# A change to a kernel

A Trainium2 kernel in raw Bass. Each change is traced through the code before it is run; then its result is given, and at the end why.

## The inputs

From the reference program:

~~~python
D_MODEL = 1024
BATCH = 1
SEQ = 1024
DEPTH = 1
DEC_BATCH = 1
DEC_SEQ = 32
PAST_LEN = 512
CHUNK = 64
N_META = 16
D_RG = 1024
N_RG_HEADS = 16
RG_HEAD_DIM = D_RG // N_RG_HEADS
RG_CONV = 4
RG_C = 8.0
D_CV = 1024
CV_CONV = 31
D_MIX = D_RG + D_CV
D_IN = 2 * D_RG + 3 * D_CV
EPS = 1e-6
kernel_name = 'hymba_rglru_conformer_stream_step'
_drawn_inputs = setup_inputs
def setup_inputs(seed: int = 0) -> dict:
    key = jax.random.key(seed)
    ks = jax.random.split(key, 24)
    f32 = jnp.float32
    nrm = lambda k, s, sc: jax.random.normal(k, s, f32) * sc
    u = jax.random.uniform(ks[12], (DEPTH, D_RG), f32, 0.9, 0.999)
    a0 = u ** (1.0 / RG_C)
    lam = jnp.log(a0) - jnp.log1p(-a0)
    return {
        'x_prompt': nrm(ks[0], (BATCH, SEQ, D_MODEL), 1.0),
        'x_sample': nrm(ks[1], (DEC_BATCH, DEC_SEQ, D_MODEL), 1.0),
        'state_rg_h': nrm(ks[2], (DEPTH, DEC_BATCH, D_RG), 0.5),
        'state_rg_conv': nrm(ks[3], (DEPTH, DEC_BATCH, RG_CONV - 1, D_RG), 1.0),
        'state_cv_conv': nrm(ks[4], (DEPTH, DEC_BATCH, CV_CONV - 1, D_CV), 0.5),
        'meta_tokens': nrm(ks[5], (N_META, D_MODEL), 1.0),
        'pre_norm_g': 1.0 + nrm(ks[6], (DEPTH, D_MODEL), 0.02),
        'w_in': nrm(ks[7], (DEPTH, D_MODEL, D_IN), D_MODEL ** -0.5),
        'rg_conv_w': nrm(ks[8], (DEPTH, RG_CONV, D_RG), RG_CONV ** -0.5),
        'rg_conv_b': nrm(ks[9], (DEPTH, D_RG), 0.02),
        'rg_wa': nrm(ks[10], (DEPTH, N_RG_HEADS, RG_HEAD_DIM, RG_HEAD_DIM), RG_HEAD_DIM ** -0.5),
        'rg_ba': nrm(ks[11], (DEPTH, D_RG), 0.02),
        'rg_wx': nrm(ks[13], (DEPTH, N_RG_HEADS, RG_HEAD_DIM, RG_HEAD_DIM), RG_HEAD_DIM ** -0.5),
        'rg_bx': nrm(ks[14], (DEPTH, D_RG), 0.02),
        'rg_lambda': lam,
        'cv_conv_w': nrm(ks[15], (DEPTH, CV_CONV, D_CV), CV_CONV ** -0.5),
        'cv_conv_b': nrm(ks[16], (DEPTH, D_CV), 0.02),
        'cv_ln_g': 1.0 + nrm(ks[17], (DEPTH, D_CV), 0.02),
        'cv_ln_b': nrm(ks[18], (DEPTH, D_CV), 0.02),
        'cv_w_pw2': nrm(ks[19], (DEPTH, D_CV, D_CV), D_CV ** -0.5),
        'cv_b_pw2': nrm(ks[20], (DEPTH, D_CV), 0.02),
        'w_out': nrm(ks[21], (DEPTH, D_MIX, D_MODEL), D_MIX ** -0.5),
        'post_norm_g': 1.0 + nrm(ks[22], (DEPTH, D_MODEL), 0.02),
    }
def setup_inputs(seed=0):
    import zlib
    import numpy as np
    out = dict(_drawn_inputs(seed))
    spreads = {}
    factors = {'rg_ba': 8.0,
     'rg_bx': 8.0,
     'cv_conv_b': 2.737,
     'cv_ln_g': 4.788,
     'cv_ln_b': 5.623,
     'cv_b_pw2': 3.459,
     'post_norm_g': 3.99}
    for name, (base, spread) in spreads.items():
        noise = np.random.default_rng([zlib.crc32(name.encode()), seed]).standard_normal(out[name].shape)
        drawn = base * np.exp(spread * noise) if base else spread * noise
        out[name] = __import__('jax').numpy.asarray(drawn.astype(out[name].dtype))
    for name, factor in factors.items():
        out[name] = (out[name] * factor).astype(out[name].dtype)
    return out
~~~

## The kernel

This version passes the check below. Parts that the changes do not touch are left out, as marked.

~~~python
from contextlib import ExitStack
import numpy as np
import concourse.bass as bass
from concourse import mybir
from concourse.alu_op_type import AluOpType as ALU
F32 = mybir.dt.float32
F32R = mybir.dt.float32r
ACT = mybir.ActivationFunctionType
P = 128
D = 1024
KT = D // P
META, SEQ, DEC = 16, 1024, 32
T = META + SEQ + DEC
TO = SEQ + DEC
EPS = 1e-6
XCH = [(0, 358), (358, 358), (716, 356)]
OCH = 352
assert sum(n for _, n in XCH) == T and 3 * OCH == TO
# ... lines 19 to 22 left out
R_CH = R_LEN // 3
# ... lines 24 to 28 left out
V_SAMPLE_IN = CPAD + META + SEQ + CPAD
V_IN = V_SAMPLE_IN + DEC
C_LEN = SEQ + CPAD + DEC
C_SAMPLE = SEQ + CPAD
C_CH = C_LEN // 3
assert 3 * C_CH == C_LEN and META + C_LEN + CPAD == V_IN
P_CW, P_RW, P_RB, P_BA, P_BX, P_LAM, P_CB, P_LG, P_LB, P_B2, P_PG, P_H0, P_RS, P_CS = (
    0, 31, 35, 36, 37, 38, 39, 40, 41, 42, 43, 44, 45, 48)
PAR = P_CS + CPAD
Q_CW, Q_BA, Q_BX, Q_SP, Q_NSP = PAR, PAR + CW, PAR + CW + 1, PAR + CW + 2, PAR + CW + 3
PARQ = Q_NSP + 1
O_HP, O_HS, O_RP, O_RS, O_CP, O_CS = 0, 1, 2, 5, 8, 38
NOUT = O_CS + CPAD
# ... lines 42 to 49 left out
X_BANK = [0, 2, 6]
LAST_BANK = {"x": [0, 1, 2], "gc": [3, 4, 0], "gr": [0, 7, 3]}
LAST_GATE2_BANK = (3, 4)
MEAN_BANK, VAR_BANK = 1, 4
PW_BANK = [4, 0]
# ... lines 55 to 57 left out
LATE_PW, LATE_OUT = 0, KT
SQ_TILES = [0, 1, 2, 3, 4, 6]
SQ_SLOT = {0: 0, 1: 1, 2: 2, 3: 3, 4: 0, 6: 1, 7: 2}
HI_ACT, HI_DVE = [0, 1, 2, 4, 5, 7], [3, 6]
LO_POOL, LO_DVE = [1, 4, 6], [0, 2, 3, 5, 7]
DER_STEPS = 22
# ... lines 64 to 70 stand in the diff
          y_prompt, y_sample, rg_h_p, rg_c_p, cv_c_p, rg_h_s, rg_c_s, cv_c_s):
    top = [(nc.sbuf_base + 31) // 32 * 32]
    def take(nbytes):
        at = top[0]
        top[0] = at + (nbytes + 31) // 32 * 32
        assert top[0] <= nc.sbuf_usable_end, (top[0], nc.sbuf_usable_end)
        return at
    def at(name, shape, dt, offset):
        return nc.alloc_sbuf_tensor_at(name, [P] + shape, dt, offset=offset)
    def new(name, shape, dt=F32):
        return at(name, shape, dt, take(4 * int(np.prod(shape))))
    act_hi_at = top[0]
    act_hi = new("act_hi", [KT, T], F32R)
    act_lo = new("act_lo", [KT, T], F32R)
    conv_at = take(4 * KT * C_LEN)
    conv_out = at("conv_out", [KT, C_LEN], F32, conv_at)
    yc_lo = at("yc_lo", [KT, C_LEN], F32R, conv_at)
    wstage_at = take(2 * 4 * D)
    wstage = at("wstage", [2, KT, P], F32, wstage_at)
    w_hi = new("w_hi", [2, KT, P], F32R)
    w_lo = new("w_lo", [2, KT, P], F32R)
    w2_at = take(2 * 4 * D)
    w2_hi = at("w2_hi", [KT, P], F32R, w2_at)
    w2_lo = at("w2_lo", [KT, P], F32R, w2_at + 4 * D)
    par = new("par", [KT, PARQ])
    ident = new("ident", [P])
    mean_w = new("mean_w", [P])
    eps_col = new("eps_col", [1])
    WHI = [w_hi[:, 0], w_hi[:, 1], w2_hi[:, :, :]]
    WLO = [w_lo[:, 0], w_lo[:, 1], w2_lo[:, :, :]]
# ... lines 101 to 136 left out
    tanh_g = put("tanh_g", [T])
    cv_in = put("cv_in", [2, V_IN])
    csum = put("csum", [C_LEN])
    assert 4 * D <= 4 * R_LEN
    par_rows = at("par_rows", [D], F32, arena)
    put2, spot = phase(cv_bufs)
    sqs = put2("sqs", [4, C_LEN])
    sq5 = at("sq5", [C_LEN], F32, w2_at)
    rstd_at = spot[0]
    rstd_b = put2("rstd_b", [C_LEN])
    silu_l = at("silu_l", [2, TO], F32, cv_bufs)
    state_rows = at("state_rows", [D], F32, rstd_at)
    assert arena + 4 * KT * TO <= cv_bufs
    yr = at("yr", [KT, TO], F32, arena)
    yr_lo = at("yr_lo", [KT, TO], F32R, arena)
    put3, _ = phase(arena + 4 * KT * TO)
    o_tok = put3("o_tok", [9, D])
    rs_o = put3("rs_o", [2, 9])
    put4, spot = phase(w2_at)
    o_c = put4("o_c", [2, YCH[0][1]])
# ... lines 157 to 164 stand in the diff
    yr_spill = nc.dram_tensor("yr_spill", [KT, P, TO], F32, kind="Internal").ap()
    ctx = ExitStack()
    with ctx:
        def sem(name):
            return ctx.enter_context(nc.semaphore(name))
        x_loaded = [sem(f"x_loaded{i}") for i in range(4)]
# ... lines 171 to 190 left out
        late_los = sem("late_los")
# ... lines 192 to 251 left out
        oproj = sem("oproj")
        half_done = sem("half_done")
        o_copied = sem("o_copied")
        o_sq = sem("o_sq")
        o_ssq = sem("o_ssq")
        ss_done = sem("ss_done")
        o_turned = sem("o_turned")
# ... lines 259 to 266 stand in the diff
        w_pw_v = cv_w_pw2.rearrange("d (k p) e -> p (d k) e", p=P)
        w_out_v = w_out.rearrange("d (h k p) e -> p (d h k) e", h=2, p=P)
        xp_v = x_prompt.rearrange("b t d -> (b t) d")
        xs_v = x_sample.rearrange("b t d -> (b t) d")
        first = P - META
        x_tiles = [[(0, meta_tokens, 0, META), (META, xp_v, 0, first)]]
        for t in range(1, 8):
            x_tiles.append([(0, xp_v, first + (t - 1) * P, P)])
        x_tiles.append([(0, xp_v, SEQ - META, META), (META, xs_v, 0, DEC)])
        x_rows = [P] * 8 + [META + DEC]
        NX = len(x_tiles)
        x_dmas = [len(t) for t in x_tiles]
# ... lines 279 to 286 stand in the diff
                   (P_RS, state_rg_conv[0, 0]), (P_CS, state_cv_conv[0, 0])]
        def hi_done(engine, k):
            if k in HI_DVE:
                engine.wait_ge(v_hi_dve, 2 * HI_DVE.index(k) + 2)
            else:
                engine.wait_ge(v_hi, 2 * HI_ACT.index(k) + 2)
        block = ctx.enter_context(nc.Block())
        @block.sync
        def _(sp):
            def load_x(t):
                for row, src, r0, n in x_tiles[t]:
                    if t >= 4:
                        sp.wait_ge(x_normed, t - 3)
                    sp.dma_start(x_in[row:row + n, t % 4, :], src[r0:r0 + n, :]).then_inc(x_loaded[t % 4], 16)
            def load_w(slot, src):
                sp.dma_start(wstage[:, slot], src).then_inc(w_loaded[slot], 16)
            def w_in_cols(s, c):
                return w_in_v[:, :, bass.ds(c * P + COLUMN[s] * D, P)]
# ... lines 305 to 307 left out
            sp.dma_start(g_bcast[:, :], pre_norm_g.broadcast_to([P, D])).then_inc(g_loaded, 16)
# ... lines 309 to 320 left out
            def loop_loads(c, fst=False, last=False):
# ... lines 322 to 333 left out
                if not fst:
                    sp.wait_ge(y_done, 2 * c)
                    after_reg_wait()
                    sp.dma_start(yr_spill[bass.ds(c - 1, 1)], y_rg[:, :]).then_inc(yr_out, 16)
# ... lines 338 to 342 left out
                sp.dma_start(silu_spill[bass.ds(c, 1)], silu_gc[:, :]).then_inc(sgc_out, 16)
# ... lines 344 to 359 left out
            sp.wait_ge(late_los, LATE_PW + 1)
            load_w(0, w_pw_v[:, :, 2 * P:3 * P])
            sp.wait_ge(late_los, LATE_PW + 2)
            load_w(1, w_pw_v[:, :, 3 * P:4 * P])
            with sp.Fori(0, 2) as p:
                for h in range(2):
                    sp.wait_ge(yc, p * 2 + h + 1)
                    after_reg_wait()
                    sp.dma_start(silu_l[:, h], silu_spill[bass.ds(p * 2 + h + 2, 1)])\
                        .then_inc(silu_loaded[h], 16)
                    sp.wait_ge(late_los, p * 2 + LATE_PW + 3 + h)
                    after_reg_wait()
                    load_w(h, w_pw_v[:, :, bass.ds(p * (2 * P) + (h + 4) * P, P)])
# ... lines 373 to 376 left out
            sp.dma_start(yr[:, :, :], yr_spill.rearrange("k p t -> p k t")).then_inc(yr_in, 16)
            for h in range(2):
                sp.wait_ge(yc, 4 + h + 1)
                sp.dma_start(silu_l[:, h], silu_spill[6 + h]).then_inc(silu_loaded[h], 16)
                sp.wait_ge(late_los, LATE_PW + 7 + h)
                load_w(h, w_out_v[:, (1 - h) * KT:(2 - h) * KT, 0:P])
            with sp.Fori(1, KT) as e:
                for h in range(2):
# ... lines 385 to 408 stand in the diff
            pool.memset(mean_w[:, :], 1.0 / D).then_inc(consts, 1)
            pool.memset(eps_col[:, :], EPS).then_inc(consts, 1)
            pool.memset(gate_h[:, :, :].bitcast(F32), 0.0).then_inc(consts, 1)
            pool.memset(gate_l[:, :, :].bitcast(F32), 0.0).then_inc(consts, 1)
            pool.wait_ge(consts, 5)
            pool.affine_select(out=ident[:, :], in_=ident[:, :], compare_op=ALU.not_equal, fill=1.0,
                               base=0, pattern=[[-1, P]], channel_multiplier=1).then_inc(consts, 1)
            TT = pool.tensor_tensor
            def take_wait():
                pool.sem_inc(pool_steps, 1)
            def w_lo_part(slot, stage, n):
                pool.wait_ge(w_his, n)
                TT(WLO[slot], wstage[:, stage], WHI[slot], ALU.subtract).then_inc(w_los, 1)
            def add_one(d):
                pool.wait_ge(g_read, 2 * d + 2)
                take_wait()
                pool.tensor_scalar(tanh_g[:, :], tanh_g[:, :], 1.0, None, ALU.add).then_inc(one_added, 1)
            def conv_input(d, b):
                pool.wait_ge(v_copied, 3 * d + 3)
                pool.wait_ge(one_added, d + 1)
                for lo, hi, src in ((CPAD, CPAD + META + SEQ, tanh_g[:, 0:META + SEQ]),
                                    (V_SAMPLE_IN, V_IN, tanh_g[:, META + SEQ:T])):
                    TT(cv_in[:, b, lo:hi], src, cv_in[:, b, lo:hi], ALU.mult).then_inc(glu_done, 1)
            def rg_low(c):
# ... lines 433 to 435 left out
                TT(rg_xl[:, :], rg_x[:, :], rg_xh[:, :], ALU.subtract).then_inc(rgxl, 1)
            def y_part(c, gr_reads=None):
                pool.wait_ge(h_done, 2 * c + 2)
                pool.wait_ge(gr_read, gr_reads or 2 * c + 2)
                TT(y_rg[:, 0:SEQ], rb[:, META:META + SEQ], y_rg[:, 0:SEQ], ALU.mult).then_inc(y_done, 1)
                TT(y_rg[:, SEQ:TO], rb[:, R_SAMPLE:R_SAMPLE + DEC], y_rg[:, SEQ:TO], ALU.mult)\
                    .then_inc(y_done, 1)
            def sum_channels(k):
# ... lines 444 to 447 left out
                TT(total, total, conv_out[:, bass.ds(k, 1), :], ALU.add).then_inc(csummed, 1)
            def tile(c, b, second=False, sums=True):
# ... lines 450 to 459 left out
                if second:
                    pool.wait_ge(conv_done, 2)
                    TT(csum[:, :], conv_out[:, 0, :], conv_out[:, 1, :], ALU.add).then_inc(csummed, 1)
                elif sums and not (isinstance(c, int) and c == 1):
                    sum_channels(c - 1)
            def load_par(rows):
                for row, src in rows:
                    pool.dma_start(par_rows[row:row + src.shape[0], :], src).then_inc(par_loaded, 16)
# ... lines 468 to 470 left out
            for m, w in enumerate((rg_wa, rg_wx)):
# ... lines 472 to 478 left out
            pool.memset(rg_in[:, R_SAMPLE_IN + DEC:R_IN + 1], 0.0).then_inc(pads, 1)
# ... lines 480 to 493 left out
            y_part(KT - 2)
            pool.wait_ge(proj, 3 * N_IN)
            for k in LO_POOL:
                hi_done(pool, k)
                TT(act_lo[:, k, 0:SEQ], conv_out[:, k, 0:SEQ], act_hi[:, k, 0:SEQ],
                   ALU.subtract).then_inc(v_lo[0], 1)
                TT(act_lo[:, k, SEQ:TO], conv_out[:, k, C_SAMPLE:C_LEN], act_hi[:, k, SEQ:TO],
                   ALU.subtract).then_inc(v_lo[0], 1)
            y_part(KT - 1, 2 * KT + 1)
            pool.wait_ge(st_rows, 2)
            for dst, row, n in ((rg_h_p[0], O_HP, 1), (rg_h_s[0], O_HS, 1), (rg_c_p[0, 0], O_RP, RPAD),
                                (rg_c_s[0, 0], O_RS, RPAD), (cv_c_p[0, 0], O_CP, CPAD),
# ... lines 506 to 516 stand in the diff
                pe.matmul(out, wh, xh, start=start, stop=False)
                pe.matmul(out, wh, xl, start=False, stop=False)
                return pe.matmul(out, wl, xh, start=False, stop=stop)
            def chunk(s, j, bank=None, between={}):
                bank = BANK[s][j] if bank is None else bank
                c0, n = (META + j * OCH, OCH) if s in ("gr", "gc") else XCH[j]
                w = WSLOT[s]
                for k in range(KT):
                    mm = product(ps[:, bank, 0:n], WHI[w][:, k], WLO[w][:, k],
                                 act_hi[:, k, c0:c0 + n], act_lo[:, k, c0:c0 + n], k == 0, k == KT - 1)
                    if k in between:
                        turn_x(between[k])
                mm.then_inc(proj, 1)
            def turn_x(t):
                rows = x_rows[t]
# ... lines 532 to 534 left out
                for k in range(KT):
                    mm = pe.transpose(ps[:, X_BANK[t % 3] + k // 4, k % 4 * P:k % 4 * P + rows],
                                      x_norm[0:rows, t % 2, k * P:(k + 1) * P], ident[0:rows, 0:rows])
                mm.then_inc(x_turned, 1)
            def gate_chunk(j, banks):
                for m, bank in enumerate(banks):
                    mm = product(ps[:, bank, 0:R_CH], gate_h[:, m], gate_l[:, m],
                                 rg_xh[:, j * R_CH:(j + 1) * R_CH], rg_xl[:, j * R_CH:(j + 1) * R_CH],
                                 True, True)
                    mm.then_inc(gates, 1)
# ... lines 545 to 606 left out
            for k in range(KT):
                mm = pe.transpose(ps[:, 7 * (k // 4), k % 4 * P:k % 4 * P + PAR],
# ... lines 609 to 637 left out
            for j in range(3):
                mm = pe.matmul(ps[:, MEAN_BANK + j, 0:C_CH], mean_w[:, :], csum[:, j * C_CH:(j + 1) * C_CH],
                               start=True, stop=True)
            mm.then_inc(mean_done, 1)
            chunk("gr", 1, LAST_BANK["gr"][1])
            for k in SQ_TILES:
# ... lines 644 to 647 left out
                for j in range(3):
                    mm = pe.matmul(ps[:, VAR_BANK + j, 0:C_CH], mean_w[:, :], sqs[:, SQ_SLOT[k], j * C_CH:(j + 1) * C_CH],
                                   start=(k == 0), stop=(k == SQ_TILES[-1]))
                mm.then_inc(sq_used, 1)
# ... lines 652 to 657 left out
            def pw_pair(p, fst):
                for h in range(2):
                    pe.wait_ge(late_los, p * 2 + LATE_PW + h + 1)
# ... lines 661 to 666 left out
                    for k in range(KT):
# ... lines 668 to 672 left out
                        for j in range(3):
                            mm = product(ps[:, PW_BANK[h] + j, 0:OCH], WHI[h][:, k], WLO[h][:, k],
                                         act_hi[:, k, j * OCH:(j + 1) * OCH],
                                         act_lo[:, k, j * OCH:(j + 1) * OCH], k == 0, k == KT - 1)
                    mm.then_inc(pw, 1)
# ... lines 678 to 688 left out
            for k in range(KT):
                mm = pe.transpose(ps[0:NOUT, 3 + 4 * (k // 4), k % 4 * P:(k % 4 + 1) * P],
                                  states[:, k, :], ident[:, :])
            mm.then_inc(st_turned, 1)
            halves = [(act_hi, yc_lo), (act_lo, yr_lo)]
            def o_steps(h, k, j, start, stop, aside=False):
                hi, lo = halves[h]
                c0, n = YCH[j]
                return product(ps[:, j, 0:n], WHI[h][:, k], WLO[h][:, k],
                               y0_hi[:, c0:c0 + n] if aside else hi[:, k, c0:c0 + n],
                               lo[:, k, c0:c0 + n], start, stop)
            def turn_out(e, j, fst):
                pe.wait_ge(o_copied, e * 3 + j + 1)
                if not fst:
                    pe.wait_ge(o_placed, e * 3 + j - 2)
                for i, (c0, rows) in enumerate(out_tiles[j]):
# ... lines 705 to 719 stand in the diff
                        if h == 0:
                            pe.wait_ge(o_sq, e * 3 - 2 + j)
                        for k in range(KT):
# ... lines 723 to 736 stand in the diff
                for k in range(KT):
                    pe.wait_ge(yl, h * KT + k + 1)
                    for j in range(3):
                        mm = o_steps(h, k, j, h == 0 and k == 0, h == 1 and k == KT - 1,
                                     aside=(h == 0 and k == 0))
                        if h == 1 and k == KT - 1:
                            mm.then_inc(oproj, 1)
                if h == 0:
                    mm.then_inc(half_done, 1)
            pe.wait_ge(st_rows, 2)
# ... lines 747 to 758 stand in the diff
            def take_wait():
                act.sem_inc(act_steps, 1)
            def w_hi_part(slot, stage):
                A(WHI[slot], wstage[:, stage], ACT.Copy).then_inc(w_his, 1)
            act.preload_act_table(ACT.Sqrt)
            act.wait_ge(consts, 6)
            def x_stats(t):
                rows = x_rows[t]
# ... lines 767 to 769 left out
                A(sq_junk[0:rows, :], x_in[0:rows, t % 4, :], ACT.Square,
                  accum_out=sums[0:rows, t:t + 1]).then_inc(x_ss, 1)
                act.wait_ge(x_ss, t + 1)
                A(sums[0:rows, t:t + 1], sums[0:rows, t:t + 1], ACT.Sqrt, scale=1.0 / D,
                  bias=eps_col[0:rows, :]).then_inc(x_rt, 1)
            def x_hi_part(t):
                rows = x_rows[t]
                b = X_BANK[t % 3]
                act.wait_ge(x_turned, t + 1)
                A(act_hi[:, :, t * P:t * P + rows].rearrange("p (b k) t -> p b k t", b=2),
                  ps[:, b:b + 2, :].rearrange("p b (k t) -> p b k t", t=P)[:, :, :, 0:rows],
                  ACT.Copy).then_inc(x_hi, 1)
# ... lines 782 to 794 left out
            for i in range(2):
                A(par[:, 4 * i:4 * i + 4, 0:PAR],
                  ps[:, 7 * i, :].rearrange("p (k n) -> p k n", n=P)[:, :, 0:PAR], ACT.Copy).then_inc(par_ready, 1)
            act.wait_ge(der, 2)
            A(small[:, 1, :], small[:, 1, :], ACT.Exp, scale=-1.0).then_inc(der_exp, 1)
            def gate_tanh(d):
# ... lines 801 to 806 left out
                A(tanh_g[:, 0:716].rearrange("p (j n) -> p j n", j=2), ps[:, bank:bank + 2, 0:358], ACT.Tanh,
                  scale=0.5).then_inc(g_read, 1)
                act.wait_ge(proj, n + 3)
                A(tanh_g[:, 716:T], ps[:, bank + 2, 0:356], ACT.Tanh, scale=0.5).then_inc(g_read, 1)
            def cv_setup(d, b, reuse):
# ... lines 812 to 815 left out
                A(par_cv[:, b:b + 1, :], par[:, bass.ds(d, 1), :], ACT.Copy).then_inc(par_cv_set, 1)
                A(cv_in[:, b:b + 1, CPAD + META + SEQ:V_SAMPLE_IN],
                  par[:, bass.ds(d, 1), P_CS:P_CS + CPAD], ACT.Copy, scale=2.0).then_inc(cv_state_set, 1)
            def copy_v(d, b):
# ... lines 820 to 823 left out
                A(cv_in[:, b, CPAD:CPAD + 716].rearrange("p (j n) -> p j n", j=2),
                  ps[:, banks[0]:banks[0] + 2, 0:358], ACT.Copy).then_inc(v_copied, 1)
                act.wait_ge(proj, n + 3)
                A(cv_in[:, b, CPAD + 716:CPAD + META + SEQ], ps[:, banks[2], 0:324], ACT.Copy).then_inc(v_copied, 1)
                A(cv_in[:, b, V_SAMPLE_IN:V_IN], ps[:, banks[2], 324:356], ACT.Copy).then_inc(v_copied, 1)
            def rg_setup(c, b, fst, reuse):
# ... lines 830 to 832 left out
                A(par_rg[:, b:b + 1, :], par[:, bass.ds(c, 1), :], ACT.Copy).then_inc(par_rg_set, 1)
# ... lines 834 to 846 left out
            def root(c):
                act.wait_ge(q_done, c + 1)
                A(rc[:, :], rc[:, :], ACT.Sqrt, scale=0.25).then_inc(root_done, 1)
            def rg_input(c, b, n, fst, banks=BANK["x"]):
# ... lines 851 to 860 left out
                A(rg_x[:, :], rg_in[:, 0:R_LEN], ACT.Identity, scale=par_rg[:, b, P_RW:P_RW + 1],
                  bias=par_rg[:, b, P_RB:P_RB + 1]).then_inc(rtap0, 1)
# ... lines 863 to 869 left out
            def gates_chunk(c, b, j, banks):
                cols = slice(j * R_CH, (j + 1) * R_CH)
                for m, (bank, dst, bias) in enumerate(zip(banks, (ra, rd), (Q_BA, Q_BX))):
                    act.wait_ge(gates, 6 * c + 2 * j + m + 1)
                    A(dst[:, cols], ps[:, bank, 0:R_CH], ACT.Tanh, scale=0.5,
                      bias=par_rg[:, b, bias:bias + 1]).then_inc(gates_read, 1)
            def decay(c, b, fst):
# ... lines 877 to 880 left out
                A(rb[:, :], ra[:, :], ACT.Tanh, scale=par_rg[:, b, Q_SP:Q_SP + 1],
                  bias=par_rg[:, b, Q_SP:Q_SP + 1]).then_inc(th_done, 1)
                act.wait_ge(th_done, c + 1)
                A(ra[:, :], ra[:, :], ACT.Exp, scale=par_rg[:, b, Q_NSP:Q_NSP + 1],
                  bias=par_rg[:, b, Q_NSP:Q_NSP + 1]).then_inc(a_done, 1)
# ... lines 886 to 964 left out
            for k in range(KT):
# ... lines 966 to 971 left out
                A(sqs[:, SQ_SLOT[k], :], conv_out[:, k, :], ACT.Square).then_inc(squared, 1)
            act.preload_act_table_set("natural_log_exp_and_others")
            act.wait_ge(sq_used, len(SQ_TILES))
            A(rstd_b[:, :].rearrange("p (j n) -> p j n", j=3), ps[:, VAR_BANK:VAR_BANK + 3, 0:C_CH], ACT.Ln,
              bias=eps_col[:, :]).then_inc(ln_rstd, 1)
            act.wait_ge(ln_rstd, 1)
            A(rstd_b[:, :], rstd_b[:, :], ACT.Exp, scale=-0.5).then_inc(ln_rstd, 1)
            act.preload_act_table(ACT.Silu)
            for step, k in (("silu", 0), ("silu", 1), ("hi", 0), ("silu", 2), ("hi", 1), ("silu", 3),
                            ("hi", 2), ("silu", 4), ("silu", 5), ("hi", 4), ("silu", 6), ("hi", 5),
                            ("silu", 7), ("hi", 7)):
                if step == "silu":
                    act.wait_ge(z_done, k + 1)
                    A(conv_out[:, k, :], conv_out[:, k, :], ACT.Silu, scale=par[:, k, P_LG:P_LG + 1],
                      bias=par[:, k, P_LB:P_LB + 1]).then_inc(ln_silu, 1)
                else:
                    act.wait_ge(ln_silu, k + 1)
                    act.wait_ge(proj, 3 * N_IN)
                    A(act_hi[:, k, 0:SEQ], conv_out[:, k, 0:SEQ], ACT.Copy).then_inc(v_hi, 1)
                    A(act_hi[:, k, SEQ:TO], conv_out[:, k, C_SAMPLE:C_LEN], ACT.Copy).then_inc(v_hi, 1)
# ... lines 992 to 1017 left out
            A(y0_hi[:, :], conv_out[:, 0, 0:TO], ACT.Copy).then_inc(yh, 1)
            act.wait_ge(pw, KT)
            for k in range(1, KT):
                act.wait_ge(yc, k + 1)
                A(act_hi[:, k, 0:TO], conv_out[:, k, 0:TO], ACT.Copy).then_inc(yh, 1)
# ... lines 1023 to 1026 left out
            A(act_hi[:, 0, 0:TO], y0_hi[:, :].bitcast(F32), ACT.Copy).then_inc(y0_placed, 1)
            act.wait_ge(st_turned, 1)
            for i in range(2):
                A(state_rows[0:NOUT, i * 512:(i + 1) * 512], ps[0:NOUT, 3 + 4 * i, :], ACT.Copy)\
                    .then_inc(st_rows, 1)
            act.wait_ge(yr_in, 16)
            for k in range(KT):
                A(act_lo[:, k, 0:TO], yr[:, k, :], ACT.Copy).then_inc(yh, 1)
            n_loads = [3 * KT + 1 + KT // 2, 2 * KT + 1 + KT // 2]
            def o_chunk(e, j, fst):
                c0, n = YCH[j]
                act.wait_ge(oproj, e * 3 + j + 1)
                if not (fst and j < 2):
                    act.wait_ge(o_turned, e * 3 + (0, -1, 1)[j])
                take_wait()
                A(o_c[:, j % 2:j % 2 + 1, 0:n], ps[:, j:j + 1, 0:n], ACT.Copy,
                  scale=par[:, bass.ds(e, 1), P_PG:P_PG + 1].rearrange("p a n -> p (a n)"))\
                    .then_inc(o_copied, 1)
                if not (fst and j == 0):
                    act.wait_ge(o_ssq, e * 3 + j)
                A(ps[:, 3, 0:n], ps[:, j, 0:n], ACT.Square).then_inc(o_sq, 1)
            def o_tile(e, fst):
                act.wait_ge(half_done, e + 1)
                act.wait_ge(w_loaded[0], e * 16 + 16 * (n_loads[0] + 1))
                w_hi_part(0, 0)
                for j in range(3):
                    o_chunk(e, j, fst)
                    if j == 1 and not fst:
                        act.wait_ge(oproj, e * 3 + 3)
                        act.wait_ge(w_loaded[1], e * 16 + 16 * (n_loads[1] + 1))
                        w_hi_part(1, 1)
                if fst:
                    act.wait_ge(w_loaded[1], 16 * (n_loads[1] + 1))
                    w_hi_part(1, 1)
            o_tile(0, True)
            with act.Fori(1, KT - 1) as e:
# ... lines 1063 to 1089 stand in the diff
            def w_lo_part(slot, stage, hi_count):
                dve.wait_ge(w_his, hi_count)
                TT(WLO[slot], wstage[:, stage], WHI[slot], ALU.subtract).then_inc(late_los, 1)
            def x_norm_part(t):
                rows = x_rows[t]
                dve.wait_ge(x_rt, t + 1)
                dve.reciprocal(sums[0:rows, t:t + 1], sums[0:rows, t:t + 1]).then_inc(x_rs, 1)
# ... lines 1097 to 1101 left out
                STT(out=x_norm[0:rows, t % 2, :], in0=x_in[0:rows, t % 4, :], scalar=sums[0:rows, t:t + 1],
                    in1=g_bcast[0:rows, :], op0=ALU.mult, op1=ALU.mult).then_inc(x_normed, 1)
            def x_lo_part(t):
                rows = x_rows[t]
                b = X_BANK[t % 3]
                dve.wait_ge(x_hi, t + 1)
                src = ps[:, b:b + 2, :].rearrange("p b (k t) -> p (b k) t", t=P)[:, :, 0:rows]
                TT(act_lo[:, :, t * P:t * P + rows], src, act_hi[:, :, t * P:t * P + rows],
# ... lines 1110 to 1121 left out
            lam = par[:, :, P_LAM]
# ... lines 1123 to 1125 left out
            TT(z, lam, neg, ALU.max).then_inc(der, 1)
# ... lines 1127 to 1140 left out
            TS(par[:, :, Q_NSP], poly, -8.0, None, ALU.mult).then_inc(der, 1)
            TS(par[:, :, Q_CW:Q_CW + CW], par[:, :, P_CW:P_CW + CW], 0.5, None, ALU.mult).then_inc(der, 1)
            TS(par[:, :, Q_BA:Q_BA + 2], par[:, :, P_BA:P_BA + 2], 0.5, None, ALU.mult).then_inc(der, 1)
# ... lines 1144 to 1146 left out
            def tap(d, b, k):
                src, w = cv_in[:, b, META + k:META + k + C_LEN], par_cv[:, b, Q_CW + k:Q_CW + k + 1]
                if k > 0:
                    dve.wait_ge(taps, d * CPAD + k)
                if k == 0:
                    TS(acc, src, w, par_cv[:, b, P_CB:P_CB + 1], ALU.mult, ALU.add).then_inc(taps, 1)
                elif k < CPAD:
                    STT(out=acc, in0=src, scalar=w, in1=acc, op0=ALU.mult,
                        op1=ALU.add).then_inc(taps, 1)
                else:
                    STT(out=conv_out[:, bass.ds(d, 1), :].rearrange("p a n -> p (a n)"), in0=src, scalar=w,
                        in1=acc, op0=ALU.mult, op1=ALU.add).then_inc(conv_done, 1)
# ... lines 1159 to 1161 left out
            def conv_start(d, b, fst):
# ... lines 1163 to 1168 left out
                for o, i in ((O_CP, META + SEQ), (O_CS, V_IN - CPAD)):
                    TS(states[:, bass.ds(d, 1), o:o + CPAD], cv_in[:, b:b + 1, i:i + CPAD],
                       0.5, None, ALU.mult).then_inc(cv_saved, 1)
# ... lines 1172 to 1242 left out
            TT(csum[:, :], csum[:, :], conv_out[:, c, :], ALU.add).then_inc(csummed, 1)
# ... lines 1244 to 1246 left out
            for k in range(KT):
                t = conv_out[:, k, :].rearrange("p (j n) -> p j n", j=3)
                TT(t, t, ps[:, MEAN_BANK:MEAN_BANK + 3, 0:C_CH], ALU.subtract).then_inc(centred, 1)
            dve.wait_ge(squared, 6)
            TT(sqs[:, SQ_SLOT[4], :], sqs[:, SQ_SLOT[4], :], sq5[:, :], ALU.add).then_inc(sq_paired, 1)
            dve.wait_ge(squared, 8)
            TT(sqs[:, SQ_SLOT[6], :], sqs[:, SQ_SLOT[6], :], sqs[:, SQ_SLOT[7], :], ALU.add).then_inc(sq_paired, 1)
# ... lines 1254 to 1263 left out
            for step, k in (("z", 0), ("z", 1), ("z", 2), ("z", 3), ("lo", 0), ("z", 4), ("z", 5),
                            ("lo", 2), ("hi", 3), ("lo", 3), ("z", 6), ("z", 7), ("hi", 6), ("lo", 5),
                            ("lo", 7)):
                if step == "z":
                    TT(conv_out[:, k, :], conv_out[:, k, :], rstd_b[:, :], ALU.mult).then_inc(z_done, 1)
                elif step == "hi":
                    dve.wait_ge(ln_silu, k + 1)
                    dve.wait_ge(proj, 3 * N_IN)
                    dve.tensor_copy(act_hi[:, k, 0:SEQ], conv_out[:, k, 0:SEQ]).then_inc(v_hi_dve, 1)
                    dve.tensor_copy(act_hi[:, k, SEQ:TO], conv_out[:, k, C_SAMPLE:C_LEN]).then_inc(v_hi_dve, 1)
# ... lines 1274 to 1280 left out
            def pw_out(p, last=False):
                for h in range(2):
                    k = p * 2 + h
                    if last and h == 1:
# ... lines 1285 to 1287 left out
                    STT(out=conv_out[:, bass.ds(k, 1), 0:TO].rearrange("p a (j n) -> p (a j) n", j=3),
                        in0=ps[:, PW_BANK[h]:PW_BANK[h] + 3, 0:OCH],
                        scalar=par[:, bass.ds(k, 1), P_B2:P_B2 + 1].rearrange("p a n -> p (a n)"),
                        in1=silu_l[:, h].rearrange("p (j n) -> p j n", j=3), op0=ALU.add,
                        op1=ALU.mult).then_inc(yc, 1)
                    if last and h == 1:
# ... lines 1294 to 1296 left out
            def yc_low(k):
                dve.wait_ge(yh, k + 1)
                TT(yc_lo[:, k, 0:TO], conv_out[:, k, 0:TO], y0_hi[:, :] if k == 0 else act_hi[:, k, 0:TO],
# ... lines 1300 to 1307 left out
                pw_out(p)
            pw_out(KT // 2 - 1, last=True)
            for k in range(4, KT):
                yc_low(k)
            for k in range(KT):
                dve.wait_ge(yh, KT + k + 1)
# ... lines 1314 to 1325 stand in the diff
                dve.wait_ge(o_sq, e * 3 + j + 1)
                if fst:
                    dve.tensor_copy(ssq[:, c0:c0 + n], ps[:, 3, 0:n]).then_inc(o_ssq, 1)
                else:
                    dve.wait_ge(o_ssq, e * 3 + j - 2)
                    TT(ssq[:, c0:c0 + n], ssq[:, c0:c0 + n], ps[:, 3, 0:n], ALU.add).then_inc(o_ssq, 1)
            w_lo_part(0, 0, N_OUT + 3)
            dve.wait_ge(st_out, 16 * 6)
            for j in range(3):
                add_squares(0, j, True)
            w_lo_part(1, 1, N_OUT + 4)
            for j in range(2):
                place(0, j)
            with dve.Fori(1, KT - 1) as e:
                place(e - 1, 2)
                w_lo_part(0, 0, e * 2 + N_OUT + 3)
                add_squares(e, 0, False)
                add_squares(e, 1, False)
                place(e, 0)
                w_lo_part(1, 1, e * 2 + N_OUT + 4)
                add_squares(e, 2, False)
# ... lines 1347 to 1379 stand in the diff
_OUTS = [(1, SEQ, D), (1, DEC, D), (1, 1, D), (1, 1, RPAD, D), (1, 1, CPAD, D),
         (1, 1, D), (1, 1, RPAD, D), (1, 1, CPAD, D)]
def kernel(**inputs):
    import concourse.bacc as bacc
    from concourse.bass_utils import run_bass_kernel_spmd
# ... lines 1385 to 1390 left out
    for i, shape in enumerate(_OUTS):
# ... lines 1392 to 1395 left out
~~~

## The check

Each version is built for the chip and then run in the instruction-level simulator with its race detector on. The run must end, and the outputs must be finite and agree with the reference within bounds. A version can fail by a data race, a semaphore race, a deadlock, NaN or inf, wrong values, a read of memory that it has not written, or a refusal by the build. The simulator fills memory that was never written with NaN and refuses most reads of bytes that still belong to an earlier tile.

## Change 1, to the kernel above

~~~diff
--- before.py
+++ after.py
@@ -64,7 +64,7 @@
 RTAPS_AT = [(0, 22), (1, 27), (2, 30), (4, 3), (5, 7), (6, 10), (7, 7)]
 IXQ_AT = [(1, 11), (2, 15), (3, 18), (4, 23), (5, 27), (6, 30), (7, 28)]
 SCAN_AT = [(1, 16), (2, 20), (3, 23), (4, 28), (5, 29), (7, 3), None]
-YCH = [(0, 384), (384, 384), (768, 288)]
+YCH = [(640, 416), (256, 384), (0, 256)]
 def build(nc, x_prompt, x_sample, state_rg_h, state_rg_conv, state_cv_conv, meta_tokens, pre_norm_g,
           w_in, rg_conv_w, rg_conv_b, rg_wa, rg_ba, rg_wx, rg_bx, rg_lambda, cv_conv_w, cv_conv_b,
           cv_ln_g, cv_ln_b, cv_w_pw2, cv_b_pw2, w_out, post_norm_g,
@@ -157,8 +157,15 @@
     ssq = put4("ssq", [TO])
     assert spot[0] <= w2_at + 2 * 4 * D
     y0_hi = at("y0_hi", [TO], F32R, w2_at)
-    x_res0 = at("x_res0", [2, D], F32, wstage_at)
-    x_res2 = at("x_res2", [7, D], F32, act_hi_at)
+    def in_columns(buf, k):
+        return buf[:, k:k + 4, YCH[0][0]:YCH[0][0] + D // 4]
+    act_x = at("act_x", [2 * KT, T], F32, act_hi_at)
+    x_res = at("x_res", [4, D // 4], F32, wstage_at)
+    last_sq = at("last_sq", [YCH[0][1]], F32, wstage_at + 4 * D)
+    X_HOME = [x_res[:, :, :], in_columns(act_x, 0), in_columns(act_x, 4), in_columns(conv_out, 0),
+              in_columns(conv_out, 4), in_columns(act_x, 8), in_columns(act_x, 12), in_columns(yr, 0),
+              in_columns(yr, 4)]
+    X_AFTER = [0, 1, 1, 1, 1, 2, 2, 2, 2]
     ps = nc.alloc_psum_tensor("ps", [P, 8, 512], F32)
     acc = ps[:, ACC_BANK:8, :].rearrange("p b n -> p (b n)")[:, 0:C_LEN]
     silu_spill = nc.dram_tensor("silu_spill", [KT, P, TO], F32, kind="Internal").ap()
@@ -259,8 +266,9 @@
         o_placed = sem("o_placed")
         ss_root = sem("ss_root")
         ss_rs = sem("ss_rs")
-        o_scaled = sem("o_scaled")
-        y_ready = [sem("y_ready_dve"), sem("y_ready_pool")]
+        last_half = sem("last_half")
+        last_sqd = sem("last_sqd")
+        y_ready = sem("y_ready")
         xr_loaded = [sem(f"xr_loaded{j}") for j in range(3)]
         y_stored = sem("y_stored")
         w_in_v = w_in.rearrange("d (k p) e -> p (d k) e", p=P)
@@ -279,8 +287,9 @@
         assert first + 7 * P == SEQ - META
         def x_landed(t):
             return 16 * sum(x_dmas[u] for u in range(t % 4, t + 1, 4))
-        out_tiles = [[(0, P), (128, P), (256, P)], [(384, P), (512, P), (640, P)],
-                     [(768, P), (896, P), (1024, DEC)]]
+        out_tiles = [[(640, P), (768, P), (896, P), (SEQ, DEC)], [(256, P), (384, P), (512, P)],
+                     [(0, P), (128, P)]]
+        tile_base = [0, 4, 7]
         par_src = [(P_CW, cv_conv_w[0]), (P_RW, rg_conv_w[0]), (P_RB, rg_conv_b), (P_BA, rg_ba),
                    (P_BX, rg_bx), (P_LAM, rg_lambda), (P_CB, cv_conv_b), (P_LG, cv_ln_g),
                    (P_LB, cv_ln_b), (P_B2, cv_b_pw2), (P_PG, post_norm_g), (P_H0, state_rg_h[0]),
@@ -385,24 +394,30 @@
                     sp.wait_ge(late_los, LATE_OUT + 2 * e - 1 + h)
                     after_reg_wait()
                     load_w(h, w_out_v[:, (1 - h) * KT:(2 - h) * KT, bass.ds(e * P, P)])
-            flat = [t for j in out_tiles for t in j]
             sp.wait_ge(late_los, LATE_OUT + 2 * KT)
-            for n in range(2):
-                c0, rows = flat[n]
-                sp.dma_start(x_res0[0:rows, n], xp_v[c0:c0 + rows, :]).then_inc(xr_loaded[0], 16)
-            sp.wait_ge(half_done, KT)
-            for n in range(2, 9):
-                c0, rows = flat[n]
-                src, r0 = (xp_v, c0) if c0 < SEQ else (xs_v, 0)
-                sp.dma_start(x_res2[0:rows, n - 2], src[r0:r0 + rows, :]).then_inc(xr_loaded[n // 3], 16)
-            for n, (c0, rows) in enumerate(flat):
-                dst, r0 = (y_prompt[0], c0) if c0 < SEQ else (y_sample[0], 0)
-                if n % 3 < 2:
-                    sp.wait_ge(y_ready[0], n // 3 * 2 + n % 3 + 1)
-                else:
-                    sp.wait_ge(y_ready[1], n // 3 + 1)
-                sp.dma_start(dst[r0:r0 + rows, :], o_tok[0:rows, n]).then_inc(y_stored, 16)
-            sp.wait_ge(y_stored, 16 * len(flat))
+            for j, tiles in enumerate(out_tiles):
+                for i, (c0, rows) in enumerate(tiles):
+                    n = tile_base[j] + i
+                    src, r0 = (xp_v, c0) if c0 < SEQ else (xs_v, 0)
+                    if X_AFTER[n] == 1:
+                        sp.wait_ge(last_half, 1)
+                    elif X_AFTER[n] == 2:
+                        sp.wait_ge(oproj, 3 * (KT - 1) + 1)
+                    sp.dma_start(X_HOME[n][0:rows], src[r0:r0 + rows, :].rearrange("t (a n) -> t a n", a=4))\
+                        .then_inc(xr_loaded[j], 16)
+            for j, tiles in enumerate(out_tiles):
+                for i, (c0, rows) in enumerate(tiles):
+                    n = tile_base[j] + i
+                    dst, r0 = (y_prompt[0], c0) if c0 < SEQ else (y_sample[0], 0)
+                    if j < 2:
+                        sp.wait_ge(y_ready, n + 1)
+                        sp.dma_start(dst[r0:r0 + rows, :], o_tok[0:rows, n]).then_inc(y_stored, 16)
+                    else:
+                        for h in range(2):
+                            cols = slice(h * (D // 2), (h + 1) * (D // 2))
+                            sp.wait_ge(y_ready, tile_base[2] + 2 * i + h + 1)
+                            sp.dma_start(dst[r0:r0 + rows, cols], o_tok[0:rows, n, cols]).then_inc(y_stored, 16)
+            sp.wait_ge(y_stored, 16 * (tile_base[2] + 4))
         @block.gpsimd
         def _(pool):
             pool.memset(ident[:, :], 0.0).then_inc(consts, 1)
@@ -506,11 +521,6 @@
                                 (cv_c_s[0, 0], O_CS, CPAD)):
                 pool.dma_start(dst, state_rows[row:row + n, :]).then_inc(st_out, 16)
             pool.wait_ge(st_out, 16 * 6)
-            for j in range(3):
-                n, rows = 3 * j + 2, out_tiles[j][2][1]
-                pool.wait_ge(xr_loaded[j], 16 * 3)
-                pool.wait_ge(o_scaled, j + 1)
-                TT(o_tok[0:rows, n], o_tok[0:rows, n], x_res2[0:rows, n - 2], ALU.add).then_inc(y_ready[1], 1)
         @block.tensor
         def _(pe):
             def product(out, wh, wl, xh, xl, start, stop):
@@ -705,15 +715,20 @@
                     mm = pe.transpose(ps[0:rows, 4 + j, i * P:(i + 1) * P],
                                       o_c[:, j % 2, i * P:i * P + rows], ident[:, :])
                 mm.then_inc(o_turned, 1)
-            def token_sums(j):
-                pe.wait_ge(o_ssq, 3 * (KT - 1) + j + 1)
+            def earlier_sums(j):
+                pe.wait_ge(o_ssq, 3 * (KT - 2) + j + 1)
                 if j > 0:
-                    pe.wait_ge(ss_root, 3 * j)
+                    pe.wait_ge(ss_root, tile_base[j])
                 for i, (c0, rows) in enumerate(out_tiles[j]):
-                    mm = pe.matmul(ps[0:rows, 7, i:i + 1], ssq[:, c0:c0 + rows], mean_w[:, 0:1],
-                                   start=(i == 0), stop=True, skip_group_check=True)
+                    pe.matmul(ps[0:rows, 7, i:i + 1], ssq[:, c0:c0 + rows], mean_w[:, 0:1],
+                              start=(i == 0), stop=False, skip_group_check=True)
+            def last_sums(j):
+                pe.wait_ge(last_sqd, j + 1)
+                for i, (c0, rows) in enumerate(out_tiles[j]):
+                    mm = pe.matmul(ps[0:rows, 7, i:i + 1], last_sq[:, i * P:i * P + rows], mean_w[:, 0:1],
+                                   start=False, stop=True, skip_group_check=True)
                 mm.then_inc(ss_done, 1)
-            def o_tile(e, first, last):
+            def o_tile(e, first):
                 for h in range(2):
                     pe.wait_ge(late_los, e * 2 + LATE_OUT + 1 + h)
                     for j in range(3):
@@ -723,14 +738,32 @@
                             mm = o_steps(h, k, j, h == 0 and k == 0, h == 1 and k == KT - 1)
                             if h == 1 and j > 0 and k == 2:
                                 turn_out(e, j - 1, False)
-                            if h == 1 and j > 0 and k == 3 and last:
-                                token_sums(j - 1)
                         if h == 0 and j == 2:
                             mm.then_inc(half_done, 1)
                         if h == 0 and j == 0:
                             turn_out(e - 1, 2, first)
                         if h == 1:
                             mm.then_inc(oproj, 1)
+            def last_o_tile():
+                e = KT - 1
+                for j in range(3):
+                    pe.wait_ge(o_sq, e * 3 - 2 + j)
+                    for h in range(2):
+                        if j == 0:
+                            pe.wait_ge(late_los, e * 2 + LATE_OUT + 1 + h)
+                        for k in range(KT):
+                            mm = o_steps(h, k, j, h == 0 and k == 0, h == 1 and k == KT - 1)
+                            if h == 0 and j > 0 and k == 2:
+                                last_sums(j - 1)
+                                turn_out(e, j - 1, False)
+                            if h == 1 and k == 5:
+                                earlier_sums(j)
+                        if h == 0 and j == 0:
+                            mm.then_inc(last_half, 1)
+                            turn_out(e - 1, 2, False)
+                    mm.then_inc(oproj, 1)
+                last_sums(2)
+                turn_out(e, 2, False)
             pe.wait_ge(yc, KT)
             for h in range(2):
                 pe.wait_ge(late_los, LATE_OUT + 1 + h)
@@ -747,12 +780,10 @@
             for j in range(2):
                 turn_out(0, j, True)
             pe.wait_ge(y0_placed, 1)
-            o_tile(1, True, False)
+            o_tile(1, True)
             with pe.Fori(2, KT - 1) as e:
-                o_tile(e, False, False)
-            o_tile(KT - 1, False, True)
-            turn_out(KT - 1, 2, False)
-            token_sums(2)
+                o_tile(e, False)
+            last_o_tile()
         @block.scalar
         def _(act):
             A = act.activation
@@ -1063,27 +1094,31 @@
                 o_tile(e, False)
             e = KT - 1
             act.preload_act_table(ACT.Sqrt)
+            def last_squares(j):
+                n = YCH[j][1]
+                act.wait_ge(oproj, 3 * e + j + 1)
+                if j > 0:
+                    act.wait_ge(ss_done, j)
+                A(last_sq[:, 0:n], ps[:, j, 0:n], ACT.Square).then_inc(last_sqd, 1)
+            def last_copy(j):
+                n = YCH[j][1]
+                act.wait_ge(o_turned, e * 3 + (0, -1)[j])
+                A(o_c[:, j % 2, 0:n], ps[:, j, 0:n], ACT.Copy, scale=par[:, e, P_PG:P_PG + 1])\
+                    .then_inc(o_copied, 1)
             def roots(j):
                 act.wait_ge(ss_done, j + 1)
-                for i, (c0, rows) in enumerate(out_tiles[j]):
-                    n = 3 * j + i
-                    A(rs_o[0:rows, 0, n:n + 1], ps[0:rows, 7, i:i + 1], ACT.Sqrt,
-                      bias=eps_col[0:rows, :]).then_inc(ss_root, 1)
-            def scaled(j):
-                n, rows = 3 * j + 2, out_tiles[j][2][1]
-                act.wait_ge(o_placed, 3 * e + j + 1)
-                act.wait_ge(ss_rs, n + 1)
-                A(o_tok[0:rows, n], o_tok[0:rows, n], ACT.Copy, scale=rs_o[0:rows, 1, n:n + 1])\
-                    .then_inc(o_scaled, 1)
-            o_chunk(e, 0, False)
+                n, whole = tile_base[j], sum(rows == P for c0, rows in out_tiles[j])
+                A(rs_o[:, 0, n:n + whole], ps[:, 7, 0:whole], ACT.Sqrt, bias=eps_col[:, :]).then_inc(ss_root, whole)
+                if j == 0:
+                    A(rs_o[0:DEC, 0, 3:4], ps[0:DEC, 7, 3:4], ACT.Sqrt, bias=eps_col[0:DEC, :]).then_inc(ss_root, 1)
+            last_squares(0)
+            last_copy(0)
             roots(0)
-            o_chunk(e, 1, False)
-            scaled(0)
+            last_squares(1)
+            last_copy(1)
             roots(1)
-            o_chunk(e, 2, False)
-            scaled(1)
+            last_squares(2)
             roots(2)
-            scaled(2)
         @block.vector
         def _(dve):
             STT, TT, TS = dve.scalar_tensor_tensor, dve.tensor_tensor, dve.tensor_scalar
@@ -1314,12 +1349,10 @@
                 TT(yr_lo[:, k, :], yr[:, k, :], act_lo[:, k, 0:TO], ALU.subtract).then_inc(yl, 1)
             def place(e, j):
                 dve.wait_ge(o_turned, e * 3 + j + 1)
-                n = len(out_tiles[j])
-                if j == 2:
-                    n -= 1
-                    dve.tensor_copy(o_tok[0:DEC, 8:9, bass.ds(e * P, P)],
-                                    ps[0:DEC, 6:7, n * P:(n + 1) * P])
-                dve.tensor_copy(o_tok[:, 3 * j:3 * j + n, bass.ds(e * P, P)],
+                n = 3 if j < 2 else 2
+                if j == 0:
+                    dve.tensor_copy(o_tok[0:DEC, 3:4, bass.ds(e * P, P)], ps[0:DEC, 4:5, n * P:(n + 1) * P])
+                dve.tensor_copy(o_tok[:, tile_base[j]:tile_base[j] + n, bass.ds(e * P, P)],
                                 ps[:, 4 + j, 0:n * P].rearrange("p (a n) -> p a n", n=P)).then_inc(o_placed, 1)
             def add_squares(e, j, fst):
                 c0, n = YCH[j]
@@ -1347,33 +1380,34 @@
                 place(e, 1)
             e = KT - 1
             def rstd(j):
-                for i, (c0, rows) in enumerate(out_tiles[j]):
-                    n = 3 * j + i
-                    dve.wait_ge(ss_root, n + 1)
-                    dve.reciprocal(rs_o[0:rows, 1, n:n + 1], rs_o[0:rows, 0, n:n + 1]).then_inc(ss_rs, 1)
-            def y_tile(n):
-                dve.wait_ge(o_placed, 3 * e + n // 3 + 1)
-                dve.wait_ge(xr_loaded[n // 3], 16 * 3)
-                dve.wait_ge(ss_rs, n + 1)
-                x = x_res0[:, n] if n < 2 else x_res2[:, n - 2]
-                STT(out=o_tok[:, n], in0=o_tok[:, n], scalar=rs_o[:, 1, n:n + 1], in1=x,
-                    op0=ALU.mult, op1=ALU.add).then_inc(y_ready[0], 1)
+                n, whole = tile_base[j], sum(rows == P for c0, rows in out_tiles[j])
+                dve.wait_ge(ss_root, n + len(out_tiles[j]))
+                dve.reciprocal(rs_o[:, 1, n:n + whole], rs_o[:, 0, n:n + whole]).then_inc(ss_rs, 1)
+                if j == 0:
+                    dve.reciprocal(rs_o[0:DEC, 1, 3:4], rs_o[0:DEC, 0, 3:4]).then_inc(ss_rs, 1)
+            def y_part(j, i, a0, a1):
+                n, rows = tile_base[j] + i, out_tiles[j][i][1]
+                dve.wait_ge(o_placed, 3 * e + j + 1)
+                dve.wait_ge(xr_loaded[j], 16 * len(out_tiles[j]))
+                dve.wait_ge(ss_rs, j + 2)
+                o = o_tok[0:rows, n].rearrange("p (a n) -> p a n", a=4)[:, a0:a1]
+                STT(out=o, in0=o, scalar=rs_o[0:rows, 1, n:n + 1], in1=X_HOME[n][0:rows, a0:a1],
+                    op0=ALU.mult, op1=ALU.add).then_inc(y_ready, 1)
             place(e - 1, 2)
-            add_squares(e, 0, False)
-            place(e, 0)
-            rstd(0)
-            y_tile(0)
-            add_squares(e, 1, False)
-            place(e, 1)
-            y_tile(1)
-            rstd(1)
-            y_tile(3)
-            add_squares(e, 2, False)
+            for j in range(2):
+                place(e, j)
+                rstd(j)
+                for i in range(len(out_tiles[j])):
+                    y_part(j, i, 0, 4)
+            dve.wait_ge(oproj, 3 * e + 3)
+            dve.wait_ge(o_turned, 3 * e + 1)
+            TS(o_c[:, 0, 0:YCH[2][1]], ps[:, 2, 0:YCH[2][1]], par[:, e, P_PG:P_PG + 1], None, ALU.mult)\
+                .then_inc(o_copied, 1)
             place(e, 2)
-            y_tile(4)
             rstd(2)
-            y_tile(6)
-            y_tile(7)
+            for i in range(2):
+                for a in (0, 2):
+                    y_part(2, i, a, a + 2)
 _INS = ["x_prompt", "x_sample", "state_rg_h", "state_rg_conv", "state_cv_conv", "meta_tokens", "pre_norm_g",
         "w_in", "rg_conv_w", "rg_conv_b", "rg_wa", "rg_ba", "rg_wx", "rg_bx", "rg_lambda", "cv_conv_w",
         "cv_conv_b", "cv_ln_g", "cv_ln_b", "cv_w_pw2", "cv_b_pw2", "w_out", "post_norm_g"]
~~~

### Trace

1. The diff, hunk by hunk.
 - `YCH` becomes (640,416), (256,384), (0,256).
 - The residual homes become `X_HOME` over `wstage`, `act_hi`, `conv_out`, `act_lo` and `yr`. `last_sq` goes in wstage slot 1.
 - Semaphores `last_half`, `last_sqd` and one `y_ready` replace `o_scaled` and the pair.
 - `out_tiles` becomes 4+3+2 tiles with `tile_base` [0,4,7].
 - SP: new loads and stores. Pool: its final adds are gone.
 - PE: `earlier_sums`, `last_sums` and `last_o_tile` (j outside h), using banks 0-2, 4-6 and 7.
 - ACT: `last_squares`, `last_copy` and wider `roots`.
 - DVE: new `place`, `rstd` and `y_part`, and a `TS` from bank 2.

2. Shapes. 640+416 = 1056 = TO, 256+384 = 640, and 0+256 = 256, so the cover is exact. A product of 416 fp32 fits a 512-word bank. `turn_out` for j=0 takes offsets 0, 128, 256 and 384 (32 rows) of `o_c`, ending at 416, and fills bank 4 up to column 512. `place` reads `n * P` = 384 to 512 for the DEC tile into slot 3, and three tiles into 0..2. For j=1 slots are 4..6, for j=2 they are 7..8. `o_tok` has 9. Closed.

3. Space at `w2_at`. `o_c` is 2*416*4 = 3328 bytes (a multiple of 32) and `ssq` is 4224, together 7552 of 8192. `y0_hi` (4224 bytes) still overlaps both. Does a new `o_c` or `ssq` byte get written before `y0_hi` is read? PE reads it only at h=0, k=0 of tile 0, and `o_c` waits for `oproj`, which comes at h=1, k=7. ACT's own copy out of `y0_hi` stands before its `act_lo` copies, whose `yh` DVE waits for before `yl`, and PE waits for `yl` before `oproj`, so the same `oproj` wait covers it. DVE writes `ssq` after `o_sq`, which follows on ACT. Closed.

4. Residual homes. `act_hi` takes 4*8*1072 = 34304 bytes, a multiple of 32, so `act_x` rows 8..15 are exactly `act_lo`. Each home but that of n=0 uses columns 640..895.
 - n=0 is wstage slot 0, loaded after `late_los` 24, when the last lo split has read it. That split waited for `w_his`, so the hi split is done too.
 - n=1..4 are `act_hi` and `conv_out` (= `yc_lo`), the operands of half 0. They wait for `last_half`, attached to the last half-0 product of chunk 0. Later half-0 products read columns 256..639 and 0..255 only.
 - n=5..8 are `act_lo` and `yr` (= `yr_lo`), the operands of half 1. They wait for `oproj` 22, the end of chunk 0.
 No late reader of columns 640..895 remains.

5. `last_sq` in slot 1: ACT first writes it after `oproj` 22. PE had waited for `late_los` 7*2+8+1+1 = 24 before that, so slot 1 was read. Rewrites wait for `ss_done` j, the previous `last_sums`. It occupies 1664 of 4096 bytes and does not touch `x_res`.

6. PE, last tile, e=7.
 - j=0: waits `o_sq` 19, `late_los` 23, half 0, then `turn_out(6,2)` with `o_copied` 21 and `o_placed` 18. Half 1 waits `late_los` 24; at k=5 `earlier_sums(0)` waits `o_ssq` 19. Then `oproj` 22.
 - j=1: `o_sq` 20; at k=2 `last_sums(0)` waits `last_sqd` 1, and `turn_out(7,0)` waits `o_copied` 22 and `o_placed` 19. At k=5 of half 1: `o_ssq` 20, `ss_root` 4.
 - j=2: `o_sq` 21, `last_sqd` 2, `o_copied` 23, `o_placed` 20; then `o_ssq` 21, `ss_root` 7.
 - End: `last_sqd` 3, `o_copied` 24, `o_placed` 21.
 The nested helpers keep their own `mm`, so `oproj` is attached to the product at k=7.

7. Could this close a cycle? ACT: square 0 (`oproj` 22), copy 0 (`o_turned` 21), roots 0 (`ss_done` 1), square 1 (`oproj` 23), copy 1 (`o_turned` 20), roots 1, square 2 (`oproj` 24), roots 2. PE posts `ss_done` 1 in chunk 1 needing only `last_sqd` 1, and `ss_done` 2 in chunk 2 needing only `last_sqd` 2. DVE finishes tile 6 with `place(6,1)` at `o_turned` 20, and `place(6,2)` at 21. All are supplied earlier. `half_done` now stops at 7, and the greatest remaining printed wait is ACT's 6+1 = 7. No cycle.

8. Bank 7 accumulation. `earlier_sums` uses start only at i=0, which has 128 rows and clears the bits of every quadrant; columns 1..3 then overwrite. `last_sums` has start=False and adds. The Trainium skill (PSUM) gives this idiom for disjoint columns. No other write reaches bank 7 between them. The next start waits for `ss_root` 4 or 7, after the ACT reads. `ssq` holds tiles 0..6 (`o_ssq` 19+j) and `last_sq` holds tile 7: each counted once, both before the gain.

9. Roots and reciprocals. `ss_root` goes 3, 4, 7, 9; `rstd` waits 4, 7, 9. `ss_rs` goes 1, 2, 3, 4; `y_part` waits j+2 = 2, 3, 4. The whole counts are 3, 3, 2, so no unwritten row of column 3 is read. The increment `then_inc(ss_root, whole)` is 3 on a compute instruction. The Trainium skill's constraint list says compute semaphores step by 1; whether the build enforces this is not shown. This remains a small risk.

10. `o_copied` now has two writers. Can DVE's increment satisfy PE's wait for 23? Before the `TS`, DVE ran `place(7,1)`, which waits `o_turned` 23, and that follows PE's wait for `o_copied` 23. ACT's 22 and 23 are therefore in first. DVE overwrites `o_c[:, 0]` after `turn_out(7,0)`, and ACT does not write it again. Closed.

11. Bank 2. ACT's square of `ps[:, 2, 0:n]` and DVE's `TS` from `ps[:, 2, ...]` both wait for `oproj` 24, with nothing between them. Both only read, so no bytes can differ by order. The Trainium skill (PSUM), however, lists a ScalarE read with a VectorE read of one bank and quadrant as a collision on the chip. Whether the race detector counts two reads is not shown. The suspicion stays open: a real hardware hazard, but not a conventional data race.

12. Stores. `y_ready` takes 4, then 3, then 4 increments = 11. SP waits 1..4, 5..7, then 7+2i+h+1 = 8..11. `y_stored` ends at 16*11, matching the wait. `xr_loaded` totals are 64, 48 and 32, matching `16 * len(...)`. The halves a=0..1 and 2..3 match columns 0..511 and 512..1023. DEC rows load from `xs_v` and go to `y_sample`. `y_part` operands all start at partition 0 in SBUF, legal for DVE. Pool's removed adds have no remaining waiter.

13. Weighing. Counts, homes and values agree throughout. The riskiest new accesses are the residual loads into live operand buffers, closed by `sp.wait_ge(last_half, 1)` and `sp.wait_ge(oproj, 3 * (KT - 1) + 1)`. The open doubts are the paired bank 2 reads first, then the step-by-3 increment. A pass is the likelier forecast; if it fails, bank 2 is the place.

Verdict before the run: it passes the check (chance of passing: 69 in 100).

### Result

The version failed with a data race.

~~~text
PsumBankConflict: PSUM bank conflict (core 0): DVE READ(ps) and the earlier Activation READ(ps) both use PSUM bank 2, partitions 0-31, and nothing orders them: the earlier instruction is Activation instruction #433 and engine DVE is only synchronized with Activation instructions through #432.
Prior Instruction I-4129 : ACT Activation wait:S[ss_done]>=2 out=[dt.float32@last_sq_103_set:[[416, 128], [1, 256]]] in=[dt.float32@ps_set+1024:[[4096, 128], [1, 256]], 0, 1, 0] func=ActivationFunctionType.Square  update:S[last_sqd]++1
Current Instruction I-5283 : DVE TensorScalarPtr wait:S[o_turned]>=22 out=[dt.float32@o_c_98_set:[[832, 128], [1, 256]]] in=[dt.float32@ps_set+1024:[[4096, 128], [1, 256]], dt.float32@par_58_set+834:[[904, 128], [1, 1]]] op0=AluOpType.mult reverse0=False op1=AluOpType.bypass reverse1=False apply_transpose=False is_tensor_scalar_addr=False is_scalar_tensor_tensor=False is_tensor_tensor_scan=False negate_second_output=False  update:S[o_copied]++1
~~~

## Trying a fix

Step 11 found this. Prior I-4129 is `last_squares(2)` on Activation, posting `last_sqd`; current I-5283 is DVE's `TS`, both reading bank 2 through `ps_set+1024`. DVE needs the third `last_sqd` before its read; banks 0 and 1 have no DVE reader in the last tile.

~~~diff
--- before.py
+++ after.py
@@ -1401,4 +1401,5 @@
                     y_part(j, i, 0, 4)
             dve.wait_ge(oproj, 3 * e + 3)
+            dve.wait_ge(last_sqd, 3)
             dve.wait_ge(o_turned, 3 * e + 1)
             TS(o_c[:, 0, 0:YCH[2][1]], ps[:, 2, 0:YCH[2][1]], par[:, e, P_PG:P_PG + 1], None, ALU.mult)\
~~~

The square of chunk 2 is the third and last `last_sqd` increment, so DVE's read now follows Activation's. That square waits only for `oproj` 24 and `ss_done` 2, neither of which needs `o_copied` 24, so no cycle forms. The bank 7 waits, `ss_root` totals and home loads recount correctly. What remains is a fault hidden behind the first, such as the step of 3 on `ss_root` or the shared bank 7 sums. Chance of passing: 88 in 100.

The patched version passed the check.

The run confirms the added `dve.wait_ge(last_sqd, 3)`; the patched version was not run on a chip. The wait cures the fault: DVE's read of bank 2 now starts only after ACT's square of chunk 2. It gives up only the overlap of those two reads, which was the fault itself, and keeps the `TS` on DVE as the change meant. No other printed place needs the same wait.

## Why change 1 failed

The deciding rule is in the Trainium skill (PSUM) and in the message: two different engines may not touch one bank and quadrant unordered, reads against reads included. Before change 1, `o_chunk` did both the copy and the square of each chunk on ACT, so the rule, which is between two different engines, did not apply to those two reads.

A chip is exposed too: the skill page measured a ScalarE read with a VectorE read on one bank and quadrant raising `PSUM_COLLISION`, with wrong data in the readers, when the streams overlap.

The trace in hindsight. Step 11 found the pair and left it as an open suspicion, but discounted it: "Both only read, so no bytes can differ by order" and "not a conventional data race". The first assumes that reads are harmless, while the skill page cited there says colliding reads return wrong data. The second is refuted by the result, which counts this PSUM bank conflict as a data race. The identical gate on `oproj` 24 and the lack of any DVE wait on `last_sqd` 3 were printed, enough to forecast a failure at this pair. Step 13 then ranked the open fault below a pass.

Step 9 left the increment of 3 through `then_inc(ss_root, whole)` as a risk. The patched version keeps that line and passes, so the build and the simulator accept it; that does not show that a chip would.

To carry over. When work on a PSUM bank moves from one engine to another, look for waits, direct or through a chain, that order it against every access by any other engine to the same bank and quadrant, the first engine's remaining accesses and reads against reads included; a shared wait on the producer does not order the two consumers.
